# A change to a kernel

A Trainium2 kernel in Tile for eight cores. Each change is traced through the code before it is run; then its result is given, and at the end why.

## The inputs

From the reference program:

~~~python
D_MODEL = 1024
BATCH = 1
SEQ = 2048
DEPTH = 1
HEAD_DIM = 128
DN_HEADS = D_MODEL // 256
DN_WIDTH = DN_HEADS * HEAD_DIM
CONV_WIDTH = 4
CHUNK = 64
SWA_GROUPS = ((128, 1), (512, 4), (2048, 16))
N_GROUPS = 3
SWA_HEADS = D_MODEL // 256
SWA_WIDTH = SWA_HEADS * HEAD_DIM
ROPE_DIM = HEAD_DIM // 4
ROPE_THETA = 500000.0
N_BRANCHES = 2
EPS = 1e-6
NEG_INF = -1e30
IN_SIZES = (3 * DN_WIDTH, DN_WIDTH, DN_HEADS, DN_HEADS,
            N_GROUPS * SWA_WIDTH, N_GROUPS * SWA_WIDTH, N_GROUPS * SWA_WIDTH, SWA_WIDTH,
            N_BRANCHES * D_MODEL)
IN_COLS = sum(IN_SIZES)
kernel_name = "hybrid_gated_deltanet_dilated_swa_block"
_drawn_inputs = setup_float32
def setup_float32(seed: int = 0) -> dict:
    key = jax.random.key(0)
    ks = jax.random.split(key, 13)
    f32 = jnp.float32
    x = jax.random.normal(ks[0], (BATCH, SEQ, D_MODEL), f32)
    norm_w = 1.0 + 0.02 * jax.random.normal(ks[1], (DEPTH, D_MODEL), f32)
    w_in = jax.random.normal(ks[2], (DEPTH, D_MODEL, IN_COLS), f32) * D_MODEL ** -0.5
    conv_w = jax.random.normal(ks[3], (DEPTH, CONV_WIDTH, 1, 3 * DN_WIDTH), f32) * CONV_WIDTH ** -0.5
    dn_a_log = jnp.log(jax.random.uniform(ks[4], (DEPTH, DN_HEADS), f32, 1.0, 16.0))
    dn_dt_bias = 0.1 * jax.random.normal(ks[5], (DEPTH, DN_HEADS), f32)
    dn_norm_w = 1.0 + 0.02 * jax.random.normal(ks[6], (DEPTH, HEAD_DIM), f32)
    q_norm_w = 1.0 + 0.02 * jax.random.normal(ks[7], (DEPTH, N_GROUPS, HEAD_DIM), f32)
    k_norm_w = 1.0 + 0.02 * jax.random.normal(ks[8], (DEPTH, N_GROUPS, HEAD_DIM), f32)
    w_branch_dn = jax.random.normal(ks[9], (DEPTH, DN_WIDTH, D_MODEL), f32) * DN_WIDTH ** -0.5
    w_branch_swa = jax.random.normal(ks[10], (DEPTH, SWA_WIDTH, D_MODEL), f32) * SWA_WIDTH ** -0.5
    w_out = jax.random.normal(ks[11], (DEPTH, D_MODEL, D_MODEL), f32) * D_MODEL ** -0.5
    return {"x": x, "norm_w": norm_w, "w_in": w_in, "conv_w": conv_w, "dn_a_log": dn_a_log,
            "dn_dt_bias": dn_dt_bias, "dn_norm_w": dn_norm_w, "q_norm_w": q_norm_w, "k_norm_w": k_norm_w,
            "w_branch_dn": w_branch_dn, "w_branch_swa": w_branch_swa, "w_out": w_out}
def setup_float32(seed=0):
    import zlib
    import numpy as np
    out = dict(_drawn_inputs(seed))
    spreads = {}
    factors = {'norm_w': 5.165,
     'dn_a_log': 3.44,
     'dn_dt_bias': 8.0,
     'dn_norm_w': 8.0,
     'q_norm_w': 8.0,
     'k_norm_w': 8.0}
    for name, (base, spread) in spreads.items():
        noise = np.random.default_rng([zlib.crc32(name.encode()), seed]).standard_normal(out[name].shape)
        drawn = base * np.exp(spread * noise) if base else spread * noise
        out[name] = __import__('jax').numpy.asarray(drawn.astype(out[name].dtype))
    for name, factor in factors.items():
        out[name] = (out[name] * factor).astype(out[name].dtype)
    return out
def setup_inputs():
    return {k: jnp.asarray(v).astype(jnp.bfloat16) for k, v in setup_float32(0).items()}
~~~

## The kernel

This version passes the check below. Parts that the changes do not touch are left out, as marked.

~~~python
import contextlib
import numpy as np
import ml_dtypes
import concourse.bass as bass
import concourse.tile as tile
from concourse import mybir
from concourse.bass import Dst, RemoteDMATransfer
from concourse.libnrt import PhysicalAddress, get_dma_mask_from_physical
from concourse.libnrt import logical_to_physical_core_id
BF = mybir.dt.bfloat16
F32 = mybir.dt.float32
F16 = mybir.dt.float16
# ... lines 13 to 16 left out
NEG = -1e30
SCALE = 128.0 ** -0.5
EPS = 1e-6
C_Q, C_K, C_V, C_Z, C_BA = 0, 512, 1024, 1536, 2048
# ... lines 21 to 23 left out
def _constants():
# ... lines 25 to 29 left out
    prev = np.where(f >= p, 0.0, NEG)
# ... lines 31 to 70 left out
def kernel(tc, ins, outs):
# ... lines 72 to 92 left out
    ):
        phase = tc.block(name="front", schedule_with_timeline_sim=True)
        phase.__enter__()
        def ps(tag, shape=(128, 512), dt=F32, name="ps"):
            return pp.tile(list(shape), dt, tag=tag, name=name, bufs={"pj": 2, "dn": 3, "at": 2, "po": 1}[tag])
        xt = bp.tile([128, 3, 1024], BF, name="xt", tag="xt")
# ... lines 99 to 106 left out
        xown = x_in[0, bass.ds(pid * 256, 256), :].rearrange("(t p) d -> p t d", p=128)
# ... lines 108 to 132 left out
        def wload(c0, n, pool=None):
            w = wp.tile([128, 8, 512], BF, name="w", tag="w") if pool is None else pool.tile([128, 8, 512], BF, name="wx", tag="rawT", bufs=1)
            nc.sync.dma_start(out=w[:, :, 0:n], in_=w_in[:, :, c0:c0 + n])
            return w
# ... lines 137 to 141 left out
        def after(later, earlier):
            tc.add_manual_dep(later.ins, earlier.ins.name, mybir.DependencyInfo(mybir.DependencyClass.NoSync, mybir.DependencyReason.DATA), reason="issue order")
# ... lines 144 to 155 left out
        idle = ps("po")
# ... lines 157 to 163 left out
        pw_ps = ps("at", (128, 64), BF)
# ... lines 165 to 183 left out
        for k in range(8):
            hp = ps("dn" if k % 2 else "at", (128, 384))
            for t in (1, 2, 0):
                nc.tensor.matmul(hp[:, t * 128:(t + 1) * 128], lhsT=xt[:, t, k * 128:(k + 1) * 128], rhs=dgx[:, t, :], start=True, stop=True)
            if k % 2 == 0:
                hev = nc.scalar.activation(out=hT[:, k, :], in_=hp[:], func=AF.Copy, scale=pw[:, k:k + 1])
            else:
                hev2 = nc.vector.tensor_scalar(out=hT[:, k, :], in0=hp[:], scalar1=pw[:, k:k + 1], scalar2=None, op0=ALU.mult)
        rtab = bp.tile([128, 2, 3, 3, 2, 32], F16, name="rtab", tag="rt")
# ... lines 193 to 204 left out
        after(nc.vector.tensor_tensor(out=weff[:], in0=pw[:, 57:60], in1=pw[:, 60:63], op=ALU.mult), hev2)
# ... lines 206 to 208 left out
        a2a_in = {1: bp.tile([128, 8, 384], F16, name="a2a_in1", tag="gz1"), 2: bp.tile([128, 8, 384], F16, name="a2a_in2", tag="gz2")}
        ao = bp.tile([128, 8192], F16, name="ao", tag="ao")
        a2a_out = {g: ao[:, (g - 1) * 3072:g * 3072].rearrange("d (r f) -> d r f", r=8) for g in (1, 2)}
        back_in = ao[:, 6144:8192].rearrange("d (r f) -> d r f", r=8)
        qT0 = bp.tile([128, 4, 256], F16, name="qT0")
        kT0 = bp.tile([128, 4, 384], F16, name="kT0")
        v0 = bp.tile([128, 3, 512], F16, name="v0")
        last_proj = [None]
        def qk_tile(g, t, wq, wk):
            qks = (0, 1) if t else (1,)
            raw = sp.tile([128, 2, 4, 128], F16, name="raw", tag="raw", bufs=3)
            ssq = sp.tile([128, 2, 4], F32, name="ssq", tag="ssq")
            for qk in qks:
# ... lines 222 to 224 left out
                nc.scalar.activation(out=raw[:, qk].rearrange("p h d -> p (h d)"), in_=pj[:], func=AF.Copy)
                for h in range(4):
                    nc.scalar.activation(out=junk[:], in_=raw[:, qk, h, :], func=AF.Square, accum_out=ssq[:, qk, h:h + 1])
# ... lines 228 to 230 left out
            ra = sp.tile([128, 2, 4, 32], F32, name="ra", tag="ra", bufs=1)
            rb = sp.tile([128, 2, 4, 32], F32, name="rb", tag="rb", bufs=1)
            rc = sp.tile([128, 2, 4, 32], F32, name="rc", tag="rc", bufs=1)
            def tb(tab, a, b):
                return tab[:, t, g, sl, a:b].unsqueeze(2).broadcast_to([128, n2, 4, b - a])
            nc.gpsimd.tensor_tensor(out=ra[:, sl], in0=raw[:, sl, :, 0:32], in1=tb(ctab, 0, 32), op=ALU.mult)
            nc.gpsimd.tensor_tensor(out=rb[:, sl, :, 0:16], in0=raw[:, sl, :, 16:32], in1=tb(stab, 0, 16), op=ALU.mult)
            nc.gpsimd.tensor_tensor(out=rb[:, sl, :, 16:32], in0=raw[:, sl, :, 0:16], in1=tb(stab, 16, 32), op=ALU.mult)
            nc.gpsimd.tensor_tensor(out=rc[:, sl], in0=ra[:, sl], in1=rb[:, sl], op=ALU.add)
            rq = sp.tile([128, 2, 4], F32, name="rq", tag="rq")
            rstd(rq[:, sl, :].rearrange("p a b -> p (a b)"), ssq[:, sl, :].rearrange("p a b -> p (a b)"), 1.0 / 128, EPS, 4 * n2)
            xn = sp.tile([128, 2, 4, 128], F16, name="xn", tag="xn")
            nc.vector.tensor_tensor(out=xn[:, sl, :, 32:128], in0=raw[:, sl, :, 32:128], in1=rq[:, sl, :].unsqueeze(3).broadcast_to([128, n2, 4, 96]), op=ALU.mult)
            nc.vector.tensor_tensor(out=xn[:, sl, :, 0:32], in0=rc[:, sl], in1=rq[:, sl, :].unsqueeze(3).broadcast_to([128, n2, 4, 32]), op=ALU.mult)
            def transposed():
                tp = ps("at", (128, 2, 4, 128), F16)
# ... lines 247 to 251 left out
        def exchange(g):
            with tc.collective(replica_groups=GROUPS, stream="s%d" % g, shared_outs=[a2a_out[g]], sems=1) as cc:
                (recv,) = cc.sems
                inc = cc.remote_dma_broadcast_einops(a2a_out[g], a2a_in[g][:], remote_sem=recv, rearrange="R P S F -> S P R F")
                cc.wait_inc(recv, inc, acquire=[a2a_out[g]])
        def swa():
            for g in (2, 1):
                wq = wload(C_SQ + g * 512, 512)
                wk = wload(C_SK + g * 512, 512)
                wv = wload(C_SV + g * 512, 512)
                buf = a2a_in[g][:].rearrange("d (h p) (s i) -> d s h p i", p=2, s=3)
                def put(t, tp):
                    i0 = 64 * (t - 1)
                    src = tp[:].rearrange("d s h (i p) -> d s h p i", p=2)
                    for h2 in range(2):
                        hsl = slice(h2 * 2, h2 * 2 + 2)
                        nc.scalar.activation(out=buf[:, 0, hsl, :, i0:i0 + 64], in_=src[:, 0, hsl], func=AF.Copy)
                        nc.scalar.activation(out=buf[:, 1, hsl, :, i0:i0 + 64], in_=src[:, 1, hsl], func=AF.Copy, scale=weff[:, g:g + 1])
                t1 = qk_tile(g, 1, wq, wk)
                yield
                t2 = qk_tile(g, 2, wq, wk)
                put(1, t1())
                yield
                for hh in range(2):
# ... lines 276 to 280 left out
                    nc.scalar.activation(out=buf[:, 2, hh * 2:hh * 2 + 2], in_=pj[:].rearrange("d h (i p) -> d h p i", p=2), func=AF.Copy)
                put(2, t2())
                yield "ready"
            wq = wload(C_SQ, 512)
            wk = wload(C_SK, 512)
            wv = wload(C_SV, 512)
            def put0(t, tp):
                if t:
                    nc.scalar.activation(out=qT0[:, :, (t - 1) * 128:t * 128], in_=tp[:, 0], func=AF.Copy)
                nc.vector.tensor_scalar(out=kT0[:, :, t * 128:(t + 1) * 128], in0=tp[:, 1], scalar1=weff[:, 0:1], scalar2=None, op0=ALU.mult)
            prev = None
            for t in (0, 1, 2):
                pend = qk_tile(0, t, wq, wk)
                if prev:
                    put0(t - 1, prev())
                prev = pend
                yield
            for t in (0, 1, 2):
                pj = ps("pj")
                for k in range(8):
                    last_proj[0] = nc.tensor.matmul(pj[:], lhsT=hT[:, k, t * 128:(t + 1) * 128], rhs=wv[:, k, :], start=(k == 0), stop=(k == 7))
                nc.scalar.activation(out=v0[:, t, :], in_=pj[:], func=AF.Copy)
                if t == 1:
                    put0(2, prev())
                yield
        fill = swa()
        ba_ps = ps("at", (128, 2, 8))
        for t in range(2):
            for k in range(8):
                nc.tensor.matmul(ba_ps[:, t, :], lhsT=own(k, t), rhs=wba[:, k, :], start=(k == 0), stop=(k == 7))
# ... lines 311 to 335 left out
        if True:
            diag = bp.tile([128, 48, 128], BF, name="diag", tag="g16")
            for j in range(48):
                if j % 4 == 0:
                    dgo = nc.scalar.activation(out=diag[:, j, :], in_=ident, func=AF.Copy, scale=pw[:, 8 + j:9 + j])
# ... lines 341 to 346 left out
            for s in (2, 4, 8, 16, 32):
                zs[s] = db.tile([128, 4, 128], BF, name="Z%d" % s, tag="Z%d" % s, bufs=1)
                after(nc.gpsimd.memset(zs[s][:], 0.0), sbp)
            rawT = dp.tile([128, 12, 259], BF, name="rawT", tag="rawT", bufs=1)
            for s in range(3):
                w = dn_w[s]
                for c in range(4):
# ... lines 354 to 356 left out
                    if c % 2:
                        nc.scalar.activation(out=rawT[:, s * 4 + c, :], in_=pj[:, 0:259], func=AF.Copy)
# ... lines 359 to 361 left out
            def dn_chunk(t):
                hs = slice(t * 4, t * 4 + 4)
                tg = dp.tile([128, 4, 128], F32, name="tg", tag="f5", bufs=2)
                nc.vector.tensor_tensor(out=tg[:], in0=CF("tri").unsqueeze(1).broadcast_to([128, 4, 128]),
                                        in1=gg[:, t, :].unsqueeze(2).broadcast_to([128, 4, 128]), op=ALU.mult)
                gr = ps("dn", (128, 4, 128))
                nc.tensor.matmul(gr[:].rearrange("p a b -> p (a b)"), lhsT=CF("ones"), rhs=tg[:].rearrange("p a b -> p (a b)"), start=True, stop=True)
                gcp = ps("at", (128, 4))
                nc.tensor.matmul(gcp[:], lhsT=CF("tri"), rhs=gg[:, t, :], start=True, stop=True)
                gc = dp.tile([128, 4], F32, name="gc", tag="gc")
                nc.vector.tensor_copy(out=gc[:], in_=gcp[:])
                ngc = dp.tile([128, 4], F32, name="ngc", tag="ngc")
                nc.vector.tensor_scalar(out=ngc[:], in0=gc[:], scalar1=-1.0, scalar2=None, op0=ALU.mult)
                dg = dp.tile([128, 4], F32, name="dg", tag="dg")
                nc.vector.tensor_tensor(out=dg[:], in0=gr[:, :, 127], in1=gc[:], op=ALU.subtract)
                egc = dp.tile([128, 4], F32, name="egc", tag="egc")
                edg = dp.tile([128, 4], F32, name="edg", tag="edg")
                egl = bp.tile([128, 4], F32, name="egl%d" % t)
# ... lines 380 to 382 left out
                egr = dp.tile([128, 4, 128], BF, name="egr", tag="egr", bufs=1)
                nc.scalar.activation(out=egr[:], in_=gr[:], func=AF.Exp)
                dta = dp.tile([128, 4, 128], F32, name="dta", tag="f5", bufs=2)
                nc.vector.tensor_tensor(out=dta[:], in0=gr[:], in1=CB("ltm").unsqueeze(1).broadcast_to([128, 4, 128]), op=ALU.add)
                DT = dp.tile([128, 4, 128], BF, name="DT", tag="DT", bufs=1)
                for h in range(4):
                    nc.scalar.activation(out=DT[:, h, :], in_=dta[:, h, :], func=AF.Exp, bias=ngc[:, h:h + 1])
                yield
                y2 = []
                for s in range(3):
                    cps = ps("dn")
# ... lines 394 to 397 left out
                    tt = dp.tile([128, 512], F32, name="tt", tag="f5", bufs=2)
                    nc.scalar.activation(out=tt[:], in_=cps[:], func=AF.Tanh, scale=0.5)
                    y = dp.tile([128, 4, 128], BF, name="y", tag="y%d" % s, bufs=1)
                    nc.vector.scalar_tensor_tensor(out=y[:].rearrange("p a b -> p (a b)"), in0=tt[:], scalar=1.0, in1=cps[:], op0=ALU.add, op1=ALU.mult)
                    y2.append(y)
                    yield
                ss = dp.tile([128, 2, 4], F32, name="ssd", tag="ssd")
                for s in range(2):
                    sq = dp.tile([128, 4, 128], BF, name="sq", tag="b5")
                    nc.vector.tensor_tensor(out=sq[:], in0=y2[s][:], in1=y2[s][:], op=ALU.mult)
                    nc.vector.tensor_reduce(out=ss[:, s, :], in_=sq[:], axis=AX.X, op=ALU.add)
                rr = dp.tile([128, 8], F32, name="rr", tag="rr")
                rstd(rr[:], ss[:].rearrange("p a b -> p (a b)"), 1.0, 4 * EPS, 8)
                rk = dp.tile([128, 4], F32, name="rk", tag="rk")
                nc.vector.tensor_tensor(out=rk[:], in0=rr[:, 4:8], in1=sb[:, hs], op=ALU.mult)
                qh = dp.tile([128, 4, 128], BF, name="qh", tag="qh", bufs=1)
                kt = dp.tile([128, 4, 128], BF, name="kt", tag="kt", bufs=1)
                vk = db.tile([128, 4, 2, 128], BF, name="vk", tag="vk", bufs=2)
                kd = bp.tile([128, 4, 128], BF, name="kd%d" % t)
                for h in range(4):
                    nc.vector.tensor_scalar(out=qh[:, h, :], in0=y2[0][:, h, :], scalar1=rr[:, h:h + 1], scalar2=SCALE, op0=ALU.mult, op1=ALU.mult)
                    nc.vector.tensor_scalar(out=kt[:, h, :], in0=y2[1][:, h, :], scalar1=rk[:, h:h + 1], scalar2=None, op0=ALU.mult)
                    nc.vector.tensor_scalar(out=vk[:, h, 0, :], in0=y2[2][:, h, :], scalar1=sb[:, t * 4 + h:t * 4 + h + 1], scalar2=0.5, op0=ALU.mult, op1=ALU.mult)
                    nc.vector.tensor_scalar(out=vk[:, h, 1, :], in0=kt[:, h, :], scalar1=egc[:, h:h + 1], scalar2=None, op0=ALU.mult)
                    nc.vector.tensor_scalar(out=kd[:, h, :], in0=kt[:, h, :], scalar1=edg[:, h:h + 1], scalar2=None, op0=ALU.mult)
                yield
                tp = ps("dn", (128, 4, 2, 128), BF)
# ... lines 425 to 427 left out
                kqT = dp.tile([128, 4, 2, 128], BF, name="kqT", tag="kqT", bufs=1)
                nc.scalar.activation(out=kqT[:], in_=tp[:], func=AF.Copy)
                qgT = bp.tile([128, 4, 128], BF, name="qgT%d" % t)
                nc.vector.tensor_tensor(out=qgT[:], in0=kqT[:, :, 1, :], in1=egr[:], op=ALU.mult)
                yield
                LT = dp.tile([128, 4, 128], BF, name="LT", tag="LT", bufs=1)
                AT = bp.tile([128, 4, 128], BF, name="AT%d" % t)
                for hh in range(2):
                    gp = ps("dn", (128, 2, 2, 128))
# ... lines 437 to 441 left out
                yield
                lp = ps("dn", (128, 4, 128), BF)
                for h in range(4):
                    nc.tensor.transpose(lp[:, h, :], LT[:, h, :], ident)
                L = db.tile([128, 4, 128], BF, name="L", tag="L")
                nc.scalar.activation(out=L[:], in_=lp[:], func=AF.Copy)
                def bc(k):
                    return CB(k).unsqueeze(1).broadcast_to([128, 4, 128])
                T = db.tile([128, 4, 128], BF, name="T", tag="T%d" % t, bufs=1)
                TT = db.tile([128, 4, 128], BF, name="TT", tag="TT%d" % t, bufs=1)
                t0 = dp.tile([128, 4, 128], BF, name="t0", tag="b5")
                nc.vector.tensor_tensor(out=t0[:], in0=L[:], in1=bc("nm1"), op=ALU.mult)
                nc.vector.tensor_tensor(out=T[:], in0=t0[:], in1=bc("ident"), op=ALU.add)
                t1 = dp.tile([128, 4, 128], BF, name="t1", tag="b5")
                nc.vector.tensor_tensor(out=t1[:], in0=LT[:], in1=bc("nmT1"), op=ALU.mult)
                nc.vector.tensor_tensor(out=TT[:], in0=t1[:], in1=bc("ident"), op=ALU.add)
                yield "init"
                for s in (2, 4, 8, 16, 32):
                    yield
# ... lines 461 to 466 left out
                    nl = db.tile([128, 4, 128], BF, name="nL", tag="nL%d" % t, bufs=2)
                    nc.vector.tensor_tensor(out=nl[:], in0=L[:], in1=bc("nm%d" % s), op=ALU.mult)
                    zp = ps("dn", (128, 4, 64))
# ... lines 470 to 472 left out
                    for h2 in range(2):
                        nc.scalar.activation(out=wide_blocks(Z[:, 2 * h2:2 * h2 + 2], 1), in_=zp[:, 2 * h2:2 * h2 + 2, :].rearrange("p h (b s) -> p h b s", s=s), func=AF.Copy)
                    tp1 = ps("dn", (128, 2, 4, 64))
# ... lines 476 to 481 left out
                yield
                zp = ps("dn", (64, 4, 64))
                for h in range(4):
                    nc.tensor.matmul(zp[:, h, :], lhsT=L[:, h, 0:64], rhs=TT[:, h, 64:128], start=True, stop=True)
                Z = db.tile([64, 4, 64], BF, name="Zt", tag="nL%d" % t, bufs=2)
                nc.scalar.activation(out=Z[:], in_=zp[:], func=AF.Copy, scale=-1.0)
                tp1 = ps("dn", (64, 4, 64))
# ... lines 489 to 491 left out
                yield
                uw = bp.tile([128, 4, 2, 128], BF, name="uw%d" % t)
                for hh in range(2):
                    up = ps("dn", (128, 2, 2, 128))
                    for h2 in range(2):
                        h = hh * 2 + h2
                        nc.tensor.matmul(up[:, h2].rearrange("p a b -> p (a b)"), lhsT=TT[:, h, :], rhs=vk[:, h].rearrange("p a b -> p (a b)"), start=True, stop=True)
                    nc.scalar.activation(out=uw[:, hh * 2:hh * 2 + 2], in_=up[:], func=AF.Copy)
                wtp = ps("dn", (128, 4, 128))
                for h in range(4):
                    nc.tensor.matmul(wtp[:, h, :], lhsT=vk[:, h, 1, :], rhs=TT[:, h, :], start=True, stop=True)
                wT = bp.tile([128, 4, 128], BF, name="wT%d" % t)
                nc.vector.tensor_copy(out=wT[:], in_=wtp[:])
                st_dn[t] = dict(uw=uw, wT=wT, kd=kd, qgT=qgT, AT=AT, egl=egl)
            def attend(slot, tiles, mst, lst, store):
                n = len(tiles)
                extra = slot >= 2
                sm = dp.tile([128, 2, 256], F32, name="sm", tag="f5") if extra else lp.tile([128, 2, 256], F32, name="sm", tag="sm")
                mx = lp.tile([128, 4], F32, name="mx", tag="mx")
                for i, (q, kk, nk, mask, vs) in enumerate(tiles):
                    if i == 0:
                        s_ps = ps("dn" if extra else "at", (128, 2, 256))
                    nc.tensor.matmul(s_ps[:, i % 2, 0:nk], lhsT=q, rhs=kk, start=True, stop=True)
                    nc.vector.tensor_tensor_reduce(out=sm[:, i, 0:nk], in0=s_ps[:, i % 2, 0:nk], in1=mask, scale=1.0, scalar=-3e38,
                                                   op0=ALU.add, op1=ALU.max, accum_out=mx[:, i:i + 1])
                nc.vector.tensor_scalar(out=mst, in0=mx[:, 0:n], scalar1=SCALE, scalar2=None, op0=ALU.mult)
                nm = lp.tile([128, 4], F32, name="nm", tag="nm")
                nc.vector.tensor_scalar(out=nm[:, 0:n], in0=mx[:, 0:n], scalar1=-SCALE, scalar2=None, op0=ALU.mult)
                yield
                P = dp.tile([128, 2, 256], F16, name="P", tag="qh" if slot == 2 else "kt", bufs=1) if extra else lp.tile([128, 2, 256], F16, name="P", tag="P")
                for i, (q, kk, nk, mask, vs) in enumerate(tiles):
                    nc.scalar.activation(out=P[:, i, 0:nk], in_=sm[:, i, 0:nk], func=AF.Exp, scale=SCALE, bias=nm[:, i:i + 1], accum_out=lst[:, i:i + 1])
                rl = lp.tile([128, 4], F32, name="rl", tag="rl")
                nc.vector.reciprocal(out=rl[:, 0:n], in_=lst)
                for i, (q, kk, nk, mask, vs) in enumerate(tiles):
                    nc.vector.tensor_scalar(out=P[:, i, 0:nk], in0=P[:, i, 0:nk], scalar1=rl[:, i:i + 1], scalar2=None, op0=ALU.mult)
                yield
                PT = dp.tile([128, 2, 2, 128], F16, name="PT", tag="y%d" % (slot - 2), bufs=1) if extra else lp.tile([128, 2, 2, 128], F16, name="PT", tag="PT")
                pt_ps = ps("dn" if extra else "po", (128, 2, 2, 128), F16)
                for i, (q, kk, nk, mask, vs) in enumerate(tiles):
# ... lines 532 to 534 left out
                if nn[0] == nn[1]:
                    nc.scalar.activation(out=PT[:, :, 0:nn[0]], in_=pt_ps[:, :, 0:nn[0]], func=AF.Copy)
                else:
                    for i in range(2):
                        nc.scalar.activation(out=PT[:, i, 0:nn[i]], in_=pt_ps[:, i, 0:nn[i]], func=AF.Copy)
                yield
                o_ps = s_ps[:, :, 0:128]
                for i, (q, kk, nk, mask, vs) in enumerate(tiles):
# ... lines 543 to 549 stand in the diff
            st1 = bp.tile([128, 4, 2, 2], F32, name="st1")
            st2 = bp.tile([128, 2, 8], F32, name="st2")
            own_mask = CB("mask")[:, 128:256]
            def local(slot, blk, h0):
# ... lines 554 to 558 left out
                yield from attend(slot, tiles, st0[:, blk, 0, h0:h0 + 2], st0[:, blk, 1, h0:h0 + 2],
                                  lambda o: nc.vector.tensor_copy(out=O0T[:, h0:h0 + 2, blk * 128:(blk + 1) * 128], in_=o[:]))
            qv = bp.tile([128, 3, 1024], F16, name="qv", tag="xt")
            def prep(g):
                nb = 8 if g == 2 else 2
                Qc = qv[:, 0 if g == 2 else 2]
                vc = lp.tile([128, 1024], F16, name="vc", tag="vc", bufs=1)
# ... lines 566 to 568 left out
                vps = ps("at", (128, 8, 128), F16)
# ... lines 570 to 572 left out
                nc.scalar.activation(out=V[:, 0:4], in_=vps[:, 0:4], func=AF.Copy)
                nc.vector.tensor_copy(out=V[:, 4:8], in_=vps[:, 4:8])
                return Qc, V
            def wide(slot, Qc, V, u0):
# ... lines 577 to 583 left out
                yield from attend(slot, tiles, st2[:, 0, u0:u0 + 2], st2[:, 1, u0:u0 + 2], store)
            def mid(slot, Qc, V, n2, b):
# ... lines 586 to 593 left out
                yield from attend(slot, tiles, st1[:, 2 * n2:2 * n2 + 2, 0, b], st1[:, 2 * n2:2 * n2 + 2, 1, b],
                                  lambda o: nc.vector.tensor_copy(out=back_in[:, 4 * n2:4 * n2 + 4, b:128:2].rearrange("d (n r) m -> d n r m", n=2), in_=o[:, 0:2, :].rearrange("d n (r m) -> d n r m", r=2)))
            def together(gens, width=4):
                gens = list(gens)
                while gens:
                    for g_ in gens[:width]:
                        if next(g_, "end") == "end":
                            gens.remove(g_)
                    yield
            r1 = bp.tile([8, 4, 64], F32, name="r1")
            r2 = bp.tile([8, 16, 16], F32, name="r2")
            def attention():
                Q2, V2 = prep(2)
                yield
                yield from together([wide(u0 // 2, Q2, V2, u0) for u0 in (0, 2, 4, 6)])
                Q1, V1 = prep(1)
                yield
                yield from together([mid(2 * n2 + b, Q1, V1, n2, b) for n2 in range(2) for b in range(2)])
                s1p = ps("at", (4, 4, 128))
                for n in range(4):
                    nc.tensor.transpose(s1p[:, n, :], st1[:, n, :, :].rearrange("q a b -> q (a b)"), CF("identf"))
                s2p = ps("at", (16, 128))
                nc.tensor.transpose(s2p[:], st2[:].rearrange("q a b -> q (a b)"), CF("identf"))
                s1r = lp.tile([4, 512], F32, name="s1r", tag="sm")
# ... lines 618 to 648 stand in the diff
                    h = hh * 2 + h2
                    nc.tensor.matmul(bm[:, h2].rearrange("p a b -> p (a b)"), lhsT=d0["kd"][:, h, :], rhs=d0["uw"][:, h].rearrange("p a b -> p (a b)"), start=True, stop=True)
                nc.scalar.activation(out=B1[:, hh * 2:hh * 2 + 2, :], in_=bm[:, :, 0, :], func=AF.Copy)
                for h2 in range(2):
                    h = hh * 2 + h2
                    nc.vector.scalar_tensor_tensor(out=M1[:, h, :], in0=ident, scalar=d0["egl"][:, h:h + 1], in1=bm[:, h2, 1, :], op0=ALU.mult, op1=ALU.subtract)
            b2p = ps("dn", (128, 4, 128))
            m2p = ps("dn", (128, 4, 128))
# ... lines 657 to 660 left out
            nc.scalar.activation(out=B2[:], in_=b2p[:], func=AF.Copy)
            for h in range(4):
                nc.vector.scalar_tensor_tensor(out=M2T[:, h, :], in0=ident, scalar=d1["egl"][:, h:h + 1], in1=m2p[:, h, :], op0=ALU.mult, op1=ALU.subtract)
            mcp = ps("dn", (128, 4, 128))
            for h in range(4):
                nc.tensor.matmul(mcp[:, h, :], lhsT=M1[:, h, :], rhs=M2T[:, h, :], start=True, stop=True)
            nc.scalar.activation(out=send[:, 0], in_=mcp[:], func=AF.Copy)
            bcp = ps("dn", (128, 4, 128))
# ... lines 669 to 679 stand in the diff
                inc = cc.remote_dma_broadcast_einops(gath[:], send[:].rearrange("p a h d -> p (a h d)"), remote_sem=recv, repeat="R p f -> S p R f")
                cc.wait_inc(recv, inc, acquire=[gath[:]])
            exchange(1)
            gz2 = bp.tile([128, 3072], BF, name="gz2", tag="gz2")
            gz1 = bp.tile([128, 3072], BF, name="gz1", tag="gz1")
            szT = gz2[:, 1024:3072].rearrange("p (a b c) -> p a b c", a=2, b=4)
# ... lines 686 to 692 stand in the diff
                            h = hh * 2 + h2
                            for k in range(8):
                                nc.tensor.matmul(pj[:, h2, :], lhsT=w[:, k, h * 128:(h + 1) * 128], rhs=hT[:, k, 128:384], start=(k == 0), stop=(k == 7))
                        zt = sp.tile([128, 2, 256], F32, name="zt", tag="raw", bufs=3)
                        nc.scalar.activation(out=zt[:], in_=pj[:], func=AF.Tanh, scale=0.5)
                        zc = sp.tile([128, 2, 256], BF, name="zc", tag="xn")
                        nc.scalar.activation(out=zc[:], in_=pj[:], func=AF.Copy)
                        nc.gpsimd.tensor_scalar(out=zt[:], in0=zt[:], scalar1=1.0, scalar2=None, op0=ALU.add)
                        nc.gpsimd.tensor_tensor(out=szT[:, zi, hh * 2:hh * 2 + 2, :], in0=zt[:], in1=zc[:], op=ALU.mult)
                        yield
                for gi in range(4):
                    w = wload(C_G + gi * 512, 512, pool=dp if gi % 2 == 0 else None)
                    br, base = gi // 2, (gi % 2) * 4
                    for hh in range(2):
                        pj = ps("pj", (128, 2, 256))
                        for h2 in range(2):
                            h = hh * 2 + h2
                            for k in range(8):
                                nc.tensor.matmul(pj[:, h2, :], lhsT=w[:, k, h * 128:(h + 1) * 128], rhs=hT[:, k, 128:384], start=(k == 0), stop=(k == 7))
                        zt = sp.tile([128, 2, 256], F32, name="zt", tag="raw", bufs=3)
                        nc.scalar.activation(out=zt[:], in_=pj[:], func=AF.Tanh, scale=0.5)
                        c0_ = base + hh * 2
                        nc.gpsimd.tensor_scalar(out=gTa[:, c0_:c0_ + 2, br, :] if c0_ < 6 else gTb[:, 0:2, br, :], in0=zt[:], scalar1=0.5, scalar2=0.5, op0=ALU.mult, op1=ALU.add)
                        yield
            odnT = bp.tile([128, 4, 256], BF, name="odnT")
            def dn_out():
                nc.vector.memset(gath[:, 7, 512:1024], 0.0)
                for c in range(1, 7):
                    sps = ps("dn")
                    for h in range(4):
                        nc.tensor.matmul(sps[:, h * 128:(h + 1) * 128], lhsT=gath[:, c, h * 128:(h + 1) * 128], rhs=gath[:, c - 1, 512 + h * 128:640 + h * 128], start=True, stop=True)
                    nc.vector.tensor_tensor(out=gath[:, c, 512:1024], in0=sps[:], in1=gath[:, c, 512:1024], op=ALU.add)
                    yield
                S = db.tile([128, 4, 128], BF, name="S", tag="T0", bufs=1)
                nc.vector.tensor_copy(out=S[:].rearrange("p a b -> p (a b)"), in_=gath[:].rearrange("p c f -> p (c f)")[:, bass.ds(((pid + 7) % 8) * 1024 + 512, 512)])
                whalf = cp.tile([128, 1], F32, name="whalf")
                nc.vector.tensor_scalar(out=whalf[:], in0=pw[:, 56:57], scalar1=0.5, scalar2=None, op0=ALU.mult)
                for t in range(2):
                    d = st_dn[t]
                    vp = ps("dn", (128, 4, 128))
                    for h in range(4):
                        nc.tensor.matmul(vp[:, h, :], lhsT=d["wT"][:, h, :], rhs=S[:, h, :], start=True, stop=True)
                    vn = db.tile([128, 4, 128], BF, name="vn", tag="nL0")
                    nc.vector.tensor_tensor(out=vn[:], in0=d["uw"][:, :, 0, :], in1=vp[:], op=ALU.subtract)
                    op = ps("dn", (128, 4, 128))
                    for h in range(4):
                        nc.tensor.matmul(op[:, h, :], lhsT=d["qgT"][:, h, :], rhs=S[:, h, :], start=True, stop=False)
                        nc.tensor.matmul(op[:, h, :], lhsT=d["AT"][:, h, :], rhs=vn[:, h, :], start=False, stop=True)
                    if t == 0:
                        s2 = ps("dn", (128, 4, 128))
                        for h in range(4):
                            nc.tensor.matmul(s2[:, h, :], lhsT=d["kd"][:, h, :], rhs=vn[:, h, :], start=True, stop=True)
                        Sn = db.tile([128, 4, 128], BF, name="S", tag="L")
                        for h in range(4):
                            nc.vector.scalar_tensor_tensor(out=Sn[:, h, :], in0=S[:, h, :], scalar=d["egl"][:, h:h + 1], in1=s2[:, h, :], op0=ALU.mult, op1=ALU.add)
                        S = Sn
                    yield
                    osb = sp.tile([128, 4, 128], F32, name="osb", tag="raw", bufs=3)
                    nc.scalar.activation(out=osb[:], in_=op[:], func=AF.Copy)
                    oss = lp.tile([128, 4], F32, name="oss", tag="oss")
                    for h in range(4):
                        nc.scalar.activation(out=junk[:], in_=osb[:, h, :], func=AF.Square, accum_out=oss[:, h:h + 1])
                    orr = lp.tile([128, 4], F32, name="orr", tag="orr")
                    rstd(orr[:], oss[:], 1.0 / 128, EPS, 4)
                    on = db.tile([128, 4, 128], BF, name="on", tag="TT%d" % t, bufs=1)
                    for h in range(4):
                        nc.vector.tensor_scalar(out=on[:, h, :], in0=osb[:, h, :], scalar1=orr[:, h:h + 1], scalar2=None, op0=ALU.mult)
                    otp = ps("dn", (128, 4, 128), BF)
# ... lines 761 to 776 stand in the diff
                                        in1=CF("par").unsqueeze(1).unsqueeze(1).broadcast_to([128, 2, 4, 2]), op=ALU.mult)
            m0p = ps("at", (8, 2, 128))
            for ml in range(2):
                for blk in range(2):
                    nc.tensor.matmul(m0p[:, ml, blk * 64:(blk + 1) * 64], lhsT=l0[:, blk, ml, :], rhs=CF("pair"), start=True, stop=True)
# ... lines 782 to 787 stand in the diff
                nc.vector.tensor_copy(out=stt[ml][:, 1, :].rearrange("z (m b) -> z m b", b=2), in_=r1v[:, ml])
                nc.vector.tensor_copy(out=stt[ml][:, 2, :].rearrange("z (m b) -> z m b", b=8), in_=r2v[:, ml])
            mm = lp.tile([8, 128], F32, name="mm", tag="mm", bufs=1)
            nc.vector.tensor_tensor(out=mm[:], in0=stt[0][:, 0, :], in1=stt[0][:, 1, :], op=ALU.max)
            nc.vector.tensor_tensor(out=mm[:], in0=mm[:], in1=stt[0][:, 2, :], op=ALU.max)
            df = db.tile([8, 3, 128], F32, name="df", tag="vk", bufs=2)
            nc.vector.tensor_tensor(out=df[:], in0=stt[0][:], in1=mm[:].unsqueeze(1).broadcast_to([8, 3, 128]), op=ALU.subtract)
            ee = db.tile([8, 3, 128], F32, name="ee", tag="vk", bufs=2)
            nc.scalar.activation(out=ee[:], in_=df[:], func=AF.Exp)
            nc.vector.tensor_tensor(out=ee[:], in0=ee[:], in1=stt[1][:], op=ALU.mult)
            nc.vector.tensor_tensor(out=mm[:], in0=ee[:, 0], in1=ee[:, 1], op=ALU.add)
            nc.vector.tensor_tensor(out=mm[:], in0=mm[:], in1=ee[:, 2], op=ALU.add)
# ... lines 800 to 808 stand in the diff
                nc.vector.tensor_tensor(out=ma[:, 0], in0=ap_[:, 0], in1=O0T[:, h, p:256:2], op=ALU.mult)
                nc.vector.tensor_tensor(out=ma[:, 1:3], in0=ap_[:, 1:3], in1=back_out[:, hp, :].rearrange("d (g i) -> d g i", g=2), op=ALU.mult)
                mb = db.tile([128, 128], BF, name="mb", tag="nL0")
# ... lines 812 to 833 stand in the diff
            for half in range(2):
                w = wp.tile([128, 8, 512], BF, name="wo", tag="w")
                nc.sync.dma_start(out=w[:], in_=ins["w_out"][0].rearrange("(k p) c -> p k c", p=128)[:, :, half * 512:(half + 1) * 512])
                wo.append(w)
            mT = bp.tile([128, 8, 256], BF, name="mT", tag="hT")
            fin = bp.tile([128, 2, 2, 512], BF, name="fin", tag="rt")
            ov = out[0].rearrange("(r t p) f -> p r t f", p=128, t=2)
            def send_out(t, half, fing):
                with tc.collective(replica_groups=GROUPS, stream="fin%d%d" % (t, half), shared_outs=[fing[:, half]], sems=1) as cc:
                    (recv,) = cc.sems
                    for arm in tc.SwitchCoreId([mybir.EngineType.Pool, mybir.EngineType.SP, mybir.EngineType.Activation], n=128):
# ... lines 845 to 848 left out
                        engines = [e for e in range(16) if get_dma_mask_from_physical(here, root) >> e & 1][:8]
                        cc.remote_dma_fused([RemoteDMATransfer(
                            dma_engine_mask=sum(1 << e for e in engines), srcs=[fin[:, t, half]],
# ... lines 852 to 856 left out
            for t in range(2):
                fing = bp.tile([128, 2, 8, 512], BF, name="fing", tag="g16") if t else bp.tile([128, 2, 8, 512], BF, name="fing0", tag="ao")
                tt = slice(t * 128, (t + 1) * 128)
                for c in range(0, 8, 2):
                    yp = ps("dn", (128, 2, 128))
                    for c2 in range(2):
                        for h in range(4):
                            nc.tensor.matmul(yp[:, c2, :], lhsT=wbs[:, h, (c + c2) * 128:(c + c2 + 1) * 128], rhs=osw[:, h, tt], start=(h == 0), stop=(h == 3))
                    yg = db.tile([128, 2, 128], BF, name="yg", tag="TT%d" % (c // 2 % 2), bufs=1)
                    nc.vector.tensor_tensor(out=yg[:], in0=yp[:], in1=gate(c, 1)[:, :, tt], op=ALU.mult)
                    nc.vector.tensor_tensor(out=mT[:, c:c + 2, tt], in0=yg[:], in1=(ydn_hi if c >= 4 else ydn_lo)[:, c % 4:c % 4 + 2, tt], op=ALU.add)
                for half in range(2):
# ... lines 869 to 871 left out
                    nc.vector.tensor_tensor(out=fin[:, t, half], in0=op[:], in1=xres[:, t, half * 512:(half + 1) * 512], op=ALU.add)
                    send_out(t, half, fing)
~~~

## The check

Each version is built for the chip and then run in the instruction-level simulator with its race detector on. The run must end, and the outputs must be finite and agree with the reference within bounds. A version can fail by a data race, a semaphore race, a deadlock, NaN or inf, wrong values, a read of memory that it has not written, or a refusal by the build. The simulator fills memory that was never written with NaN and refuses most reads of bytes that still belong to an earlier tile. Tile gives a tile its slot at its first write; tiles of one tag take their slots in the order in which the code first writes them, while other ready work may be reordered; a deadlock over slots is found when the kernel is built. The race detector takes semaphore waits and drains, with what follows from them, as order. Queue order serves between TensorE's matmuls and transposes, except in the row-tile case below; on another engine it does not order a compute instruction's write after an earlier compute instruction's read, whatever the distance. It also counts as data races, when nothing orders them, two engines on one PSUM bank and 32-partition quadrant, reads included; two matmuls from different row tiles of one tiling mode into one bank and quadrant; and two Pool instructions in which different Q7 cores both read or both write the same 16 partitions, the cores being counted from each operand's start partition. A wait on an engine's compute instruction covers its earlier compute instructions. Most reads of SBUF or PSUM bytes last written under another tensor's name are refused, padding included.

## Change 1, to the kernel above

~~~diff
--- before.py
+++ after.py
@@ -543,7 +543,6 @@
                     for c, v in enumerate(vs):
                         nc.tensor.matmul(o_ps[:, i, :], lhsT=v, rhs=PT[:, i, c, :], start=(c == 0), stop=(c == len(vs) - 1))
                 store(o_ps)
-                yield
             O0T = bp.tile([128, 4, 256], F16, name="O0T")
             st0 = bp.tile([128, 2, 2, 4], F32, name="st0")
             back_out = lp1.tile([128, 8, 256], F16, name="back_out")
@@ -618,31 +617,36 @@
                 s2r = lp.tile([16, 128], F32, name="s2r", tag="P")
                 nc.vector.tensor_copy(out=s1r[:], in_=s1p[:].rearrange("k n q -> k (n q)"))
                 nc.vector.tensor_copy(out=s2r[:], in_=s2p[:])
+                yield
                 with tc.collective(replica_groups=GROUPS, stream="back", shared_outs=[back_out[:], r1[:], r2[:]], sems=1) as cc:
                     (recv,) = cc.sems
                     inc = cc.remote_dma_broadcast_einops(r1[:], s1r[:], remote_sem=recv, rearrange="Z k (S m) -> S Z k m")
                     inc += cc.remote_dma_broadcast_einops(r2[:], s2r[:], remote_sem=recv, rearrange="Z k (S m) -> S Z k m")
                     inc += cc.remote_dma_broadcast_einops(back_out[:], back_in[:], remote_sem=recv, rearrange="R P S F -> S P R F")
                     cc.wait_inc(recv, inc, acquire=[back_out[:], r1[:], r2[:]])
-                yield
-                for _ in fill:
-                    pass
+            def near():
                 yield from together([local(2 * blk + h0 // 2, blk, h0) for blk in range(2) for h0 in (0, 2)])
             att = attention()
             chains = [dn_chunk(0), dn_chunk(1)]
             for c_ in chains:
                 while next(c_) != "init":
                     pass
+            while next(fill) != "ready":
+                pass
+            phase.__exit__(None, None, None)
+            exchange(2)
+            phase = tc.block(name="solve", schedule_with_timeline_sim=True)
+            phase.__enter__()
             while chains:
                 for c_ in list(chains):
                     if next(c_, "end") == "end":
                         chains.remove(c_)
             send = bp.tile([128, 2, 4, 128], BF, name="send")
             d0, d1 = st_dn
-            B1 = db.tile([128, 4, 128], BF, name="B1", tag="TT0", bufs=1)
-            M1 = db.tile([128, 4, 128], BF, name="M1", tag="T0", bufs=1)
-            M2T = db.tile([128, 4, 128], BF, name="M2T", tag="T1", bufs=1)
-            B2 = db.tile([128, 4, 128], BF, name="B2", tag="TT1", bufs=1)
+            B1 = dp.tile([128, 4, 128], BF, name="B1", tag="b5", bufs=2)
+            M1 = dp.tile([128, 4, 128], BF, name="M1", tag="y0", bufs=1)
+            M2T = dp.tile([128, 4, 128], BF, name="M2T", tag="b5", bufs=2)
+            B2 = dp.tile([128, 4, 128], BF, name="B2", tag="y1", bufs=1)
             for hh in range(2):
                 bm = ps("dn", (128, 2, 2, 128))
                 for h2 in range(2):
@@ -669,11 +673,12 @@
             for h in range(4):
                 nc.tensor.matmul(bcp[:, h, :], lhsT=M2T[:, h, :], rhs=B1[:, h, :], start=True, stop=True)
             nc.vector.tensor_tensor(out=send[:, 1], in0=bcp[:], in1=B2[:], op=ALU.add)
-            ready = 0
-            while ready < 2:
-                ready += next(fill) == "ready"
+            while next(fill) != "ready":
+                pass
+            for _ in range(3):
+                next(fill)
+            zw0 = wload(C_Z, 512)
             phase.__exit__(None, None, None)
-            exchange(2)
             gath = bp.tile([128, 8, 1024], BF, name="gath", tag="g16")
             with tc.collective(replica_groups=GROUPS, stream="s0", shared_outs=[gath[:]], sems=1) as cc:
                 (recv,) = cc.sems
@@ -686,7 +691,7 @@
             gTa, gTb = gz1[:].rearrange("p (a b c) -> p a b c", b=2, c=256), gz2[:, 0:1024].rearrange("p (a b c) -> p a b c", b=2, c=256)
             def zgates():
                 for zi, c0 in enumerate((C_Z, C_SZ)):
-                    w = wload(c0, 512)
+                    w = wload(c0, 512) if zi else zw0
                     for hh in range(2):
                         pj = ps("pj", (128, 2, 256))
                         for h2 in range(2):
@@ -761,16 +766,26 @@
                     for h in range(4):
                         nc.tensor.transpose(otp[:, h, :], on[:, h, :], ident)
                     nc.vector.scalar_tensor_tensor(out=odnT[:, :, t * 128:(t + 1) * 128], in0=otp[:], scalar=whalf[:], in1=szT[:, 0, :, t * 128:(t + 1) * 128], op0=ALU.mult, op1=ALU.mult)
-            zg, dno = zgates(), dn_out()
-            next(zg)
-            next(zg)
+            order = tc.manual_schedule(engines={mybir.EngineType.PE, mybir.EngineType.Activation, mybir.EngineType.DVE})
+            order.__enter__()
+            zg, dno, nea = zgates(), dn_out(), near()
+            def units():
+                yield from fill
+                yield from zg
+            un = units()
+            next(un, None)
+            i = 0
+            while next(att, "end") != "end":
+                next(un, None)
+                if i >= 4:
+                    next(dno, None)
+                i += 1
             for _ in dno:
-                next(att, None)
-                next(fill, None)
-            for _ in att:
                 pass
-            next(zg)
-            next(zg)
+            next(nea)
+            next(un, None)
+            next(nea)
+            next(un, None)
             l0 = lp.tile([128, 2, 2, 8], F32, name="l0", tag="l0", bufs=1)
             for blk in range(2):
                 nc.vector.tensor_tensor(out=l0[:, blk].rearrange("q a (h p) -> q a h p", p=2), in0=st0[:, blk].unsqueeze(3).broadcast_to([128, 2, 4, 2]),
@@ -782,6 +797,12 @@
             stt = [lp.tile([8, 3, 128], F32, name="stt%d" % ml, tag="sm") for ml in range(2)]
             for ml in range(2):
                 nc.vector.tensor_copy(out=stt[ml][:, 0, :], in_=m0p[:, ml])
+            next(nea)
+            next(un, None)
+            for _ in nea:
+                pass
+            for _ in un:
+                pass
             r1v = r1[:].rearrange("z (a b) m -> z a m b", a=2)
             r2v = r2[:].rearrange("z (a b) m -> z a m b", a=2)
             for ml in range(2):
@@ -800,9 +821,26 @@
             nc.vector.reciprocal(out=mm[:], in_=mm[:])
             al = db.tile([8, 3, 128], BF, name="al", tag="L", bufs=2)
             nc.vector.tensor_tensor(out=al[:], in0=ee[:], in1=mm[:].unsqueeze(1).broadcast_to([8, 3, 128]), op=ALU.mult)
+            def gate(c, br):
+                return gTa[:, c:c + 2, br] if c < 6 else gTb[:, :, br]
+            wbd = wp.tile([128, 4, 1024], BF, name="wbd", tag="w")
+            nc.sync.dma_start(out=wbd[:], in_=ins["w_branch_dn"][0].rearrange("(k p) c -> p k c", p=128))
+            xres = bp.tile([128, 3, 1024], BF, name="xres", tag="xt")
+            nc.sync.dma_start(out=xres[:, 0:2, :], in_=xown)
+            ydn_hi = db.tile([128, 4, 256], BF, name="ydn", tag="vk", bufs=2)
+            ydn_lo = xres[:, 2, :].rearrange("p (a b) -> p a b", a=4)
+            def dn_branch(c):
+                yp = ps("dn", (128, 2, 256))
+                for c2 in range(2):
+                    for h in range(4):
+                        nc.tensor.matmul(yp[:, c2, :], lhsT=wbd[:, h, (c + c2) * 128:(c + c2 + 1) * 128], rhs=odnT[:, h, :], start=(h == 0), stop=(h == 3))
+                nc.vector.tensor_tensor(out=(ydn_hi if c >= 4 else ydn_lo)[:, c % 4:c % 4 + 2, :], in0=yp[:], in1=gate(c, 0), op=ALU.mult)
+            order.__exit__(None, None, None)
             osw = bp.tile([128, 4, 256], BF, name="osw")
             for hp in range(8):
                 h, p = hp // 2, hp % 2
+                if p == 0:
+                    dn_branch(hp)
                 ap_ = ps("at", (128, 3, 128))
                 nc.tensor.matmul(ap_[:].rearrange("d g i -> d (g i)"), lhsT=CB("sel", 8)[:, hp * 128:(hp + 1) * 128], rhs=al[:].rearrange("z g i -> z (g i)"), start=True, stop=True)
                 ma = db.tile([128, 3, 128], BF, name="ma", tag="Z%d" % (2 + 2 * p), bufs=1)
@@ -812,22 +850,6 @@
                 nc.gpsimd.tensor_tensor(out=mb[:], in0=ma[:, 0], in1=ma[:, 1], op=ALU.add)
                 nc.gpsimd.tensor_tensor(out=mb[:], in0=mb[:], in1=ma[:, 2], op=ALU.add)
                 nc.vector.tensor_tensor(out=osw[:, h, p:256:2], in0=mb[:], in1=szT[:, 1, h, p:256:2], op=ALU.mult)
-            for _ in zg:
-                pass
-            def gate(c, br):
-                return gTa[:, c:c + 2, br] if c < 6 else gTb[:, :, br]
-            wbd = wp.tile([128, 4, 1024], BF, name="wbd", tag="w")
-            nc.sync.dma_start(out=wbd[:], in_=ins["w_branch_dn"][0].rearrange("(k p) c -> p k c", p=128))
-            xres = bp.tile([128, 3, 1024], BF, name="xres", tag="xt")
-            nc.sync.dma_start(out=xres[:, 0:2, :], in_=xown)
-            ydn_hi = db.tile([128, 4, 256], BF, name="ydn", tag="vk", bufs=2)
-            ydn_lo = xres[:, 2, :].rearrange("p (a b) -> p a b", a=4)
-            for c in range(0, 8, 2):
-                yp = ps("dn", (128, 2, 256))
-                for c2 in range(2):
-                    for h in range(4):
-                        nc.tensor.matmul(yp[:, c2, :], lhsT=wbd[:, h, (c + c2) * 128:(c + c2 + 1) * 128], rhs=odnT[:, h, :], start=(h == 0), stop=(h == 3))
-                nc.vector.tensor_tensor(out=(ydn_hi if c >= 4 else ydn_lo)[:, c % 4:c % 4 + 2, :], in0=yp[:], in1=gate(c, 0), op=ALU.mult)
             wbs = wp.tile([128, 4, 1024], BF, name="wbs", tag="w")
             nc.sync.dma_start(out=wbs[:], in_=ins["w_branch_swa"][0].rearrange("(k p) c -> p k c", p=128))
             wo = []
~~~

### Trace

1. The diff in order.
 - Hunk 1 drops the last `yield` of `attend`, so each unit ends in the same step as its store.
 - Hunk 2 adds a `yield` after `s1r`/`s2r`. It moves local attention into `near()`, starts stream s2 before the chains, opens a block "solve", and moves B1, M1, M2T, B2 from `db` tags TT0/T0/T1/TT1 to `dp` tags b5/y0/b5/y1.
 - Hunk 3 drives `fill` to the second "ready" and then three steps more. It loads `zw0` (tag w) before block exit and drops `exchange(2)` there.
 - Hunk 4 uses `zw0` for the first gate.
 - Hunk 5 opens `manual_schedule` over PE, Activation and DVE and interleaves att, un, dno and nea.
 - Hunk 6 finishes nea and un after the first `stt` copies.
 - Hunk 7 moves gate, wbd, xres and ydn earlier and puts `dn_branch(hp)` in the hp loop. Hunk 8 removes the old places.

2. Fill count. `swa()` yields for g=2: plain, plain, "ready"; for g=1 the same; then three plain yields for qk t=0..2, and three for v t=0..2. The first `while next(fill) != "ready"` takes g=2's three. Lines 311-335 and the chain code may also step `fill` (lines 341-346, 354-356 and 359-361 are unseen), but before the change the loop counted two "ready" values after the chains, so no unseen step could have consumed a "ready". The second `while` takes g=1's. `exchange(1)` follows it and `exchange(2)` follows the first. Each `a2a_in[g]` is therefore written in full (`put(1)`, the wv copies, `put(2)`) before its exchange is traced.

3. Three more steps run wq, wk, wv loads and qk_tile 0, 1, 2, with `put0(0)` and `put0(1)`. The remaining v steps use `pj` and `wv`, and at t==1 `put0(2, prev())`. All remain inside the generator. `hT` is rewritten only as `mT`, at the end.

4. The tag w slots. Is there a circular wait from `zw0`? First writes on w run wq0, wk0, wv0, zw0, then C_SZ, then C_G gi=1 and 3 (gi=0 and 2 use dp "rawT"), then wbd, wbs, wo, wo. The slot count of `wp` is in the unseen lines. With three slots, zw0 needs wq0's slot, whose last readers are the qk_tile projections of t=2, traced before `wload(C_Z)`. With two, wv0 would need wq0 freed, and wq0's readers wait on nothing from wv0 (qk_tile reads wq and wk only, as far as printed names show); zw0 would then need wk0 freed, also before. With four nothing waits. No cycle at zw0.

5. The C_SZ load, in `zgates` zi=1, runs in un. Order of un: the rest of `fill` (three v steps plus an end that passes straight into zg), then zgates. C_SZ follows `zw0`'s use; needs wq0, wk0 or wv0 freed, and the v matmuls were traced earlier. zgates has 2·2 + 4·2 = 12 yields. The first `next(un)` plus one per att step drive it.

6. Attention steps. Each `attend` now has three yields: after nm, after the P scaling, after PT. `together` runs one step of all generators and then yields. It iterates `gens[:width]`, a copy, so removal is safe. Round 1, 2, 3 yield; round 4 ends all four and still yields. So wide takes four rounds. att gives: 1 (prep 2), 4, 1 (prep 1), 4, then 1 new yield after s2r, then the collective and end. That is 11 yields; the twelfth `next` traces the collective and ends. Before, five rounds were taken each time, so the dropped yield removes an empty round.

7. un steps: one first, then eleven. v steps are 3, so un by then has made 12 yields: 3 v, 9 zgates. Three zgates remain, then three `next(un)` calls around nea, plus the drain loop. dno is stepped from i=4 to 10, seven times. dn_out yields: six in the c loop, two in t (one per t), total eight; `for _ in dno: pass` finishes it. `odnT` reads `szT[:, 0]`, written by zgates zi=0 units 4 and 5 of un, traced at un's 4th and 5th `next`; the `odnT` store is traced only in t's tail, after dno step 7. The write precedes the read in trace order.

8. The manual schedule fixes PE, Activation and DVE to trace order. Does trace order contain a cross-engine wait on something traced later? Every dependency runs from an earlier traced access to a later one, so program order is itself a legal order, unless a slot first write needs a release traced later. Each rotating tag must therefore be checked for a holder whose last reader comes after the new tile's first write in trace order. Within a four-wide together this matters.

9. Wide round 1: slots 0 and 1 hold `s_ps` in "at" (2 banks), slots 2 and 3 hold `s_ps` in "dn" (3 banks). `o_ps = s_ps[:, :, 0:128]` keeps the bank until the store in round 4. So "at" is full from round 1 to round 4, and "dn" has one bank left. What is interleaved into these rounds from un and dno?
 - un: the v steps at t=1 call `put0(2, prev())`, and `prev()` is `transposed()`, which allocates `tp = ps("at", ...)`. Its trace position must be found.
 - dno: `sps = ps("dn")`, one bank at a time, and `pt_ps` of slots 2 and 3 also in "dn".

10. Position of `put0(2, prev())`. `fill` was stepped to the third yield of the qk loop (t=0, 1, 2). The next step enters the v loop at t=0. `next(un, None)` before the loop traces v t=0. Then in the loop, i=0: att traces prep(2) and yields; un traces v t=1 with `put0(2, ...)`, which takes an "at" bank after prep's `vps` and before wide round 1. Transposes fill `tp`, and put0's Activation and DVE copies free it. i=1: att traces round 1 of wide, taking both "at" banks after those releases. So the "at" allocation precedes. That answers the concern; the extra `next(un)` before the loop is what places it there.

11. The first mid round. att steps: i=0 prep2, i=1..4 wide rounds 1..4, i=5 prep1 (`vps` in "at"), i=6..9 mid rounds, i=10 s1p and s2p in "at", i=11 collective. dno starts at i=4, after wide round 4, where all `s_ps` are released. dno at i=4,5: `sps` for c=1, 2. At i=6 (mid round 1) slots 2 and 3 take two dn banks; then dno c=3 takes the third, released by its DVE add. i=7: round 2 has no PSUM; dno c=4. i=8: round 3: `pt_ps` slot 2 in "dn", the third bank, copied to PT and released, then slot 3's. Then dno c=5. i=9: round 4 stores, releasing; dno c=6, yield six. Each `sps` is freed within its own step, so one bank suffices. i=10: dno resumes: S, t=0: vp, op, s2 all in "dn", three banks with mid done; yields with `op` unread. After the while, dno continues: osb reads `op`, `otp`, then t=1. Fine: vp and s2 were read before that yield.

12. dno's t=1 needs `vp`, `op`, and `otp`: at most two live. Does nea use "dn" meanwhile? `for _ in dno` completes before `next(nea)`.

13. near with the un steps: round 1 takes both "at" banks (slots 0, 1) and two "dn". Trace: `next(nea)` round 1, un, `next(nea)` round 2, un, then l0 and `m0p = ps("at", (8, 2, 128))`. At that moment slots 0 and 1 still hold both "at" banks: their `o_ps` matmuls and `store` come in round 4, which is traced by `for _ in nea`, after m0p's first write. Round 3's step is the `next(nea)` after the stt copy, round 4 after that.

14. Is m0p really before? Diff context: `next(nea); next(un); next(nea); next(un)`, then `l0 = lp.tile`, the unchanged `m0p = ps("at", ...)` with its matmuls into `m0p[:, ml, ...]`, then `nc.vector.tensor_copy(out=stt[ml][:, 0, :], in_=m0p[:, ml])`, and only then `next(nea)`. Can s_ps of slots 0 and 1 live only to round 2? `o_ps = s_ps[:, :, 0:128]` is a view of the same tile, written in round 4 by `nc.tensor.matmul(o_ps[:, i, :], ...)`. The tile's release depends on all accessors, that store among them. near's slots are `2 * blk + h0 // 2` = 0, 1, 2, 3, so slots 0 and 1 do take "at".

15. So what happens to m0p? "at" has 2 banks: `"at": 2`. Three tiles would be live: s_ps slot 0, s_ps slot 1, m0p. m0p's matmul sits on PE, and PE is kept in trace order by `manual_schedule`, so slot 0's round-4 matmul stands behind m0p's matmul, while m0p waits for slot 0's release, which needs that later matmul and store. On this reading it is a cycle.

16. Could round counting differ, so that near is nearly finished by m0p? A re-count: attend's yields, printed: after `nm` (round 1), after P scaling (round 2), after PT copies (round 3). Lines 554-558 of `local` and 532-534 hide code, but the hunk shows 543-549 with one `yield` removed; no yield fits in 554-558, which build `tiles`. The first `next(nea)` enters together and runs round 1 of all four; the second, round 2. At m0p only two rounds have run. The l0 inputs st0 are complete: `mst` in round 1 and `lst` in round 2's Exp. So the early placement of m0p is by design of the statistics, but its bank is not free.

17. Would the scheduler avoid it by reordering? Tiles of a tag get slots in first-write order, s_ps 0, s_ps 1, then m0p; releasing s_ps 0 needs PE's o_ps matmuls. With free reordering PE could issue those before m0p, since they depend on PT only, and round 3 uses "po" for pt_ps in slots 0 and 1, not "at". The cycle therefore rests on `manual_schedule` holding PE to code order. The name and its engines argument say so; how it works is not printed. The removed code ran `for _ in att: pass` to the end of local before m0p, under which all banks were free.

18. Remaining places. B1 and M2T take b5 (bufs 2); t0, t1 and sq are dead by then, and no later b5 tile is printed. M1 on y0 and B2 on y1: attend's PT for slots 2, 3 on y0, y1 follows the combine's reads. `zw0` and gi loads are fine. `dn_branch(hp)` covers c = 0, 2, 4, 6 before the last gate; all gates are traced by then by `for _ in un`. `xres` on tag xt follows `qv`, read in mid, done. wbd waits for a w slot whose readers, the zgates, are traced before. `szT` in stream order holds.

19. Weighing. The finding is one: m0p asks for a third "at" bank while two local score tiles hold both until round 4, traced later on an engine held in order. It is certain if the manual order binds PE, and would be found at the build as a deadlock over slots. All other moves close on trace order. The forecast is a deadlock, with the doubt resting on how strictly the manual schedule binds.

Verdict before the run: it deadlocks (chance of passing: 22 in 100).

### Result

The version deadlocked.

~~~text
concourse.bass_interp.DeadlockException: Deadlock detected!
Tile fing0_2580 (needed by I-2640, InstRemoteDMABroadcastHostgenTriggerAnt from kernel.py::864) is waiting for a slot of tag 'ao' of pool 'big' (bufs=1); all of that tag's slots are held by ao_267.
Tile fing_3201 (needed by I-3261, InstRemoteDMABroadcastHostgenTriggerAnt from kernel.py::864) is waiting for a slot of tag 'g16' of pool 'big' (bufs=1); all of that tag's slots are held by gath_1597.
Tile wx_2127 (needed by I-2128, InstDMACopy from kernel.py::135) is waiting for a slot of tag 'rawT' of pool 'dna' (bufs=1); all of that tag's slots are held by wx_1934.
Tile w_2334 (needed by I-2335, InstDMACopy from kernel.py::135) is waiting for a slot of tag 'w' (without tag= or offset=, a tile's tag is its name) of pool 'wts' (bufs=4); all of that tag's slots are held by w_1458, w_1595, w_1818, w_2044.
Tile xres_2455 (needed by I-2456, InstDMACopy from kernel.py::829) is waiting for a slot of tag 'xt' of pool 'big' (bufs=1); all of that tag's slots are held by qv_497.
Tile nm_1686 (needed by I-1687, InstTensorScalarPtr from kernel.py::519) is waiting for a slot of tag 'nm' (without tag= or offset=, a tile's tag is its name) of pool 'late' (bufs=2); all of that tag's slots are held by nm_1666, nm_1676.
If the tiles on a line above must be live at the same time, raise bufs= for their tag or give some of them another tag.
Core 0, ins I-1692, InstCustomDveAnt from kernel.py::515 deadlocked waiting for instruction I-1687, InstTensorScalarPtr from kernel.py::519 to start in instruction I-1692
Core 0, ins I-1693, InstMatmult from kernel.py::514 deadlocked waiting for instruction I-1692, InstCustomDveAnt from kernel.py::515 to complete in instruction I-1693
Core 0, ins I-1694, InstCustomDveAnt from kernel.py::515 deadlocked waiting for instruction I-1693, InstMatmult from kernel.py::514 to complete in instruction I-1694
[cut]
~~~

## Trying a fix

The message leaves nm_1686 waiting for tag 'nm' of pool 'late' (bufs=2), held by nm_1666 and nm_1676; its end is cut. `together` starts four `attend` units in one round. Each writes `nm` on DVE, but the `Exp` that reads it comes a round later. `manual_schedule` now keeps slot 3's reduction I-1692 and matmul I-1693 behind I-1687. Behind them on PE stands the `un` step, whose Activation copy precedes slot 0's `Exp`, so no `nm` is freed. A repair must supply four live `nm` tiles. The finished chains' `gc` and `ngc` have the same shape and likely cost no space. Steps 13 to 15 name a like cycle: `m0p` wants a third "at" bank. "po" is idle there, and its next tile comes in round 3.

~~~diff
--- before.py
+++ after.py
@@ -516,5 +516,5 @@
                                                    op0=ALU.add, op1=ALU.max, accum_out=mx[:, i:i + 1])
                 nc.vector.tensor_scalar(out=mst, in0=mx[:, 0:n], scalar1=SCALE, scalar2=None, op0=ALU.mult)
-                nm = lp.tile([128, 4], F32, name="nm", tag="nm")
+                nm = dp.tile([128, 4], F32, name="nm", tag="gc" if slot == 2 else "ngc") if extra else lp.tile([128, 4], F32, name="nm", tag="nm")
                 nc.vector.tensor_scalar(out=nm[:, 0:n], in0=mx[:, 0:n], scalar1=-SCALE, scalar2=None, op0=ALU.mult)
                 yield
@@ -791,5 +791,5 @@
                 nc.vector.tensor_tensor(out=l0[:, blk].rearrange("q a (h p) -> q a h p", p=2), in0=st0[:, blk].unsqueeze(3).broadcast_to([128, 2, 4, 2]),
                                         in1=CF("par").unsqueeze(1).unsqueeze(1).broadcast_to([128, 2, 4, 2]), op=ALU.mult)
-            m0p = ps("at", (8, 2, 128))
+            m0p = ps("po", (8, 2, 128))
             for ml in range(2):
                 for blk in range(2):
~~~

Slots 0 and 1 keep the two 'nm' slots; slots 2 and 3 take tags whose chain tiles are dead, so round 1 can finish in every group. `m0p` is copied into both `stt` tiles before round 3 asks for "po". The other four-wide holders, `sm`, `P`, `PT` and the score banks, fit their tags as printed. No new tag is made. The risk is a tile in the left-out lines of `local`, `wide` or `mid`, or a race that the deadlock hid. Chance of passing: 77 in 100.

The patched version passed the check.

The run confirms that both hunks together end the deadlock; neither was run alone, so the `m0p` hunk is not proven necessary. The patch was not run on a chip. It cures the fault: the manual order and the four-wide rounds stay. That a repair "must supply four live `nm` tiles" was too strict. On the printed lines three would let slot 3's matmuls and the `un` step pass, since only slot 3's own `nm` write would then wait; this was not run. Lines 380-382, which likely read `gc`, were left out. `bufs=4` on `nm` would be another place, for two more small slots.

## Why change 1 failed

The deciding rule comes from the code and the message: `tc.manual_schedule` over PE, Activation and DVE holds these engines to code order, so a tile that waits for its slot also stops everything traced after it on its engine. The same loop and two slots stood in the passing kernel. There no manual order bound the engines, so the scheduler could place an Exp before the third `nm`. The two slots alone do not close the cycle: the Exp is on Activation, and it is stuck only because the `un` step's copy stands before it and needs matmuls that stand behind I-1693 on PE. The printed part of the message shows the wait up to I-1694; the way on through `un` is read from the code.

On a chip. The build stops while the instructions are being ordered, so no program exists and nothing reaches a chip.

The trace in hindsight. The forecast of a deadlock was right, but steps 13 to 17 blame `m0p`, while the message blames `nm`. Step 8 set the deciding test, "Each rotating tag must therefore be checked", but inside the attention rounds only PSUM tags were then checked, and step 18 looked at a few SBUF tags without `nm`.

Step 19, "All other moves close on trace order", is false: `nm` does not. Step 4, "With four nothing waits", is false: four slots it is, and group 1's three `w` tiles come before `wq0`, `wk0`, `wv0`, so `zw0` must wait for a slot. Step 1's "starts stream s2 before the chains" is false too: both chains are first run to "init", and `exchange(2)` stands before their remaining part.

The `m0p` cycle appears in no printed line. It lies later in the order and was not run alone; the patched version takes the bank from "po" instead. The result settles that the manual order binds, step 17's doubt. Step 16 partly rested on left-out lines.

To carry over. When a change puts engines under a manual order, count, for every rotating tag in SBUF as well as PSUM, the tiles first written before the first one's last reader is reached in code order, and compare with `bufs`. Where the count is larger, ask whether all of the tag's slots are then held and the last use of every holder stands behind the waiting write, on the same engine or through work on other engines; only then is it a deadlock.
